# A change to a kernel

A Trainium2 kernel in raw Bass. Each change is traced through the code before it is run; then its result is given, and at the end why.

## The inputs

From the reference program:

~~~python
D_MODEL = 1024
BATCH = 1
SEQ = 1024
DEPTH = 1
GRID_W = 64
EPS = 1e-6
SSD_HEADS = 16
SSD_HEADDIM = 64
D_SSD = SSD_HEADS * SSD_HEADDIM
SSD_GROUPS = 4
SSD_HPG = SSD_HEADS // SSD_GROUPS
SSD_STATE = 128
SSD_CHUNK = 128
CONV_W = 5
D_XBC = D_SSD + 2 * SSD_GROUPS * SSD_STATE
NA_HEADS = 16
NA_HEADDIM = 64
D_NA = NA_HEADS * NA_HEADDIM
NA_KH = 8
NA_KW = 16
NA_QB = 16
NA_KB = NA_QB + NA_KW
PEER_HEADS = 8
PEER_NKEYS = 128
PEER_EXPERTS = PEER_NKEYS * PEER_NKEYS
PEER_TOPK = 16
PEER_DKEY = 256
PEER_DHALF = PEER_DKEY // 2
PEER_CHUNK = 128
IN_SIZES = (D_SSD, D_XBC, SSD_HEADS, SSD_HEADS, 3 * D_NA, D_MODEL, D_MODEL)
D_IN = sum(IN_SIZES)
IN_OFFSETS = [int(o) for o in np.cumsum(IN_SIZES)[:-1]]
kernel_name = "hybrid_ssd_natten_peer_block"
_drawn_inputs = setup_inputs
def setup_inputs(seed: int = 0) -> dict:
    key = jax.random.key(seed)
    ks = jax.random.split(key, 32)
    f32 = jnp.float32
    nrm = lambda k, shape, s: jax.random.normal(k, shape, f32) * s
    dt0 = jnp.exp(jax.random.uniform(ks[8], (DEPTH, 2, SSD_HEADS), f32) * (np.log(0.1) - np.log(0.001)) + np.log(0.001))
    dt_bias = dt0 + jnp.log(-jnp.expm1(-dt0))
    a_log = jnp.log(jax.random.uniform(ks[9], (DEPTH, 2, SSD_HEADS), f32, 1.0, 16.0))
    return {
        "x": nrm(ks[0], (BATCH, SEQ, D_MODEL), 1.0),
        "c": nrm(ks[1], (BATCH, D_MODEL), 1.0),
        "w_ada": nrm(ks[2], (DEPTH, D_MODEL, 6 * D_MODEL), D_MODEL ** -0.5),
        "b_ada": nrm(ks[3], (DEPTH, 6 * D_MODEL), 0.01),
        "norm1_g": 1.0 + nrm(ks[4], (DEPTH, D_MODEL), 0.05),
        "w_in": nrm(ks[5], (DEPTH, D_MODEL, D_IN), D_MODEL ** -0.5),
        "conv_w": nrm(ks[6], (DEPTH, CONV_W, D_XBC), CONV_W ** -0.5),
        "conv_b": nrm(ks[7], (DEPTH, D_XBC), 0.01),
        "dt_bias_f": dt_bias[:, 0],
        "dt_bias_b": dt_bias[:, 1],
        "a_log_f": a_log[:, 0],
        "a_log_b": a_log[:, 1],
        "d_skip": 1.0 + nrm(ks[10], (DEPTH, SSD_HEADS), 0.1),
        "ssd_norm_g": 1.0 + nrm(ks[11], (DEPTH, D_SSD), 0.05),
        "w_ssd_br": nrm(ks[12], (DEPTH, D_SSD, D_MODEL), D_SSD ** -0.5),
        "na_rpb": nrm(ks[13], (DEPTH, NA_HEADS, 2 * NA_KH - 1, 2 * NA_KW - 1), 0.1),
        "w_na_br": nrm(ks[14], (DEPTH, D_NA, D_MODEL), D_NA ** -0.5),
        "w_out": nrm(ks[15], (DEPTH, D_MODEL, D_MODEL), D_MODEL ** -0.5),
        "norm2_g": 1.0 + nrm(ks[16], (DEPTH, D_MODEL), 0.05),
        "peer_wq": nrm(ks[17], (DEPTH, D_MODEL, PEER_HEADS * PEER_DKEY), D_MODEL ** -0.5),
        "peer_keys": nrm(ks[18], (DEPTH, 2, PEER_NKEYS, PEER_DHALF), PEER_DHALF ** -0.5),
        "peer_u": nrm(ks[19], (DEPTH, PEER_EXPERTS, D_MODEL), D_MODEL ** -0.5),
        "peer_v": nrm(ks[20], (DEPTH, PEER_EXPERTS, D_MODEL), PEER_HEADS ** -0.5),
        "final_g": 1.0 + nrm(ks[21], (D_MODEL,), 0.05),
    }
def setup_inputs(seed=0):
    import zlib
    import numpy as np
    out = dict(_drawn_inputs(seed))
    spreads = {}
    factors = {'b_ada': 3.12, 'conv_b': 6.682, 'd_skip': 4.704, 'ssd_norm_g': 2.842, 'na_rpb': 4.343}
    for name, (base, spread) in spreads.items():
        noise = np.random.default_rng([zlib.crc32(name.encode()), seed]).standard_normal(out[name].shape)
        drawn = base * np.exp(spread * noise) if base else spread * noise
        out[name] = __import__('jax').numpy.asarray(drawn.astype(out[name].dtype))
    for name, factor in factors.items():
        out[name] = (out[name] * factor).astype(out[name].dtype)
    return out
~~~

## The kernel

This version passes the check below. Parts that the changes do not touch are left out, as marked.

~~~python
import numpy as np
import concourse.bass as bass
from concourse import mybir
from contextlib import ExitStack
P = 128
SEQ, DM = 1024, 1024
TT = SEQ // P
KD = DM // P
HALF = 512
GRID_W, GRID_H = 64, SEQ // 64
EPS = 1e-6
SSD_HEADS, HEADDIM, GROUPS, HPG, STATE = 16, 64, 4, 4, 128
# ... lines 13 to 15 left out
NA_HEADS, NA_KH, NA_KW = 16, 8, 16
PAIRS = NA_HEADS // 2
COL_Z, COL_XBC = 0, DM
COL_DT = COL_XBC + D_XBC
COL_QKV = COL_DT + 2 * SSD_HEADS
COL_GATES = COL_QKV + 3 * DM
MODS = 6 * DM
BIAS_ROWS, BIAS_COLS = 17, 128
BIAS_PAD = 48
PAD_ROWS = (BIAS_ROWS + 1) // 2
SLOTS = 16
MASKED = -1.0e30
PEER_HEADS, NKEYS, TOPK, DHALF = 8, 128, 16, 128
# ... lines 29 to 31 left out
EARLY = 2
SOON = 2
def build_program(nc, a, out):
    f32, f32r = mybir.dt.float32, mybir.dt.float32r
    def scratch(name, shape):
        return nc.dram_tensor(name, shape, f32).ap()
    mod_scr = scratch("mod_scr", [MODS])
    rpb_scr = scratch("rpb_scr", [NA_HEADS, BIAS_ROWS, GRID_W, GRID_W])
# ... lines 40 to 48 stand in the diff
    x_scr = scratch("x_scr", [SEQ, DM])
    state_scr = scratch("state_scr", [TT, 2, P, DM])
    bc_scr = scratch("bc_scr", [TT, 2, P, GROUPS * STATE])
    tab_scr = scratch("tab_scr", [TT, P, 6 * SSD_HEADS])
    mask_scr = scratch("mask_scr", [P, 4, P])
    late_ssd = (x_scr, state_scr, bc_scr, tab_scr, mask_scr)
    w_in = a["w_in"][0].rearrange("(k p) n -> p k n", p=P)
    top = ExitStack()
    with top:
        def opener(ctx):
            def sb(name, shape, dt=f32):
                return ctx.enter_context(nc.sbuf_tensor(name, shape, dt))
            return sb
        def banks(ctx, name, n):
            return ctx.enter_context(nc.psum_tensor(name, [P, n * HALF], f32))
        stored = nc.alloc_semaphore(name="out_stored")
        held = []
        def sem(name):
            held.append(nc.alloc_semaphore(name=name))
            return held[-1]
# ... lines 69 to 73 left out
        ident = sb("ident", [P, P])
        y_rstd = sb("y_rstd", [P, TT])
        mid = ExitStack()
        with mid:
# ... lines 78 to 84 left out
            BT = sbm("BT", [P, GROUPS, SEQ])
            CT = sbm("CT", [P, GROUPS, SEQ])
# ... lines 87 to 89 left out
            with front:
                n1 = [opener(front)(f"n1_{part}", [P, KD, SEQ], f32r) for part in ("hi", "lo")]
                cT = opener(front)("cT", [P, KD])
# ... lines 93 to 104 stand in the diff
    ident, upto, since, after, before, ones = consts
    ROWS = 3 * KD
    ctx = ExitStack()
    with ctx:
# ... lines 109 to 111 left out
        rows = sb("rowsA", [ROWS, P])
        cols = sb("colsA", [P, ROWS])
# ... lines 114 to 244 left out
def stage_project(nc, a, opener, banks, sem, w_in, ident, ones, n1, cT, X, BT, CT, dt, dA, mod_scr, rpb_scr):
# ... lines 246 to 248 left out
    RW, RS = 2, 2
# ... lines 250 to 252 left out
    with ctx:
# ... lines 254 to 269 left out
        AC = 4 * DM // XBC_BLOCKS
# ... lines 271 to 290 left out
        with nc.Block() as block:
# ... lines 292 to 454 left out
            def _(pe):
# ... lines 456 to 500 left out
                nc.tensor.transpose(ps_t[0:MB, 0:P], mod_cols[:, :], ident[:, :]).then_inc(rows_ps, 1)
def exact_products(nc, bank, stationary, moving, ks):
    for k in ks:
# ... lines 504 to 510 stand in the diff
    BLOCKS = [(3, i, COL_V + i * HALF, ACT.Copy, TT) for i in range(2)]
    BLOCKS += [(0, i, COL_Z + i * HALF, ACT.Silu, EARLY) for i in range(2)]
# ... lines 513 to 515 left out
    CB, KH = len(BLOCKS), KD // 2
    RP, RS = KD + KH, 4
    ctx = ExitStack()
    with ctx:
# ... lines 520 to 522 left out
        staged = sb("staged", [P, RS, HALF])
        ps = [banks(ctx, f"ps_z{i}", 1) for i in range(4)]
        s_w = [sem("z_w0"), sem("z_w1")]
        s_st = [sem(f"z_st{i}") for i in range(RS)]
# ... lines 527 to 534 left out
        with nc.Block() as block:
            @block.sync
            def _(sp):
                def load(u):
                    n, half = divmod(u, 2)
                    c0 = BLOCKS[n][2]
                    sp.dma_start(w[:, half, :, :], w_in[:, half * KH:(half + 1) * KH, c0:c0 + HALF]).then_inc(s_w[half], 16)
                load(0)
                load(1)
                for m, (n, t) in enumerate(items):
                    if n + 1 < CB and t in (0, 1):
# ... lines 546 to 554 stand in the diff
            def _(act):
                def split_hi(n, k):
# ... lines 557 to 562 left out
                for m, (n, t) in enumerate(items):
                    tiles = BLOCKS[n][4]
# ... lines 565 to 604 left out
    BLOCKS = 2 * KD
# ... lines 606 to 610 left out
        row = sb("qk_row", [P, 2, SEQ])
        bias = sb("bias", [P, 2, SLOTS, GRID_W])
# ... lines 613 to 700 left out
def stage_ssd(nc, a, opener, banks, sem, consts, X, BT, CT, dt, dA, zg_scr, y_rstd, y_scr, late_ssd):
    f32r = mybir.dt.float32r
    ALU, ACT = mybir.AluOpType, mybir.ActivationFunctionType
    ident, upto, since, after, before, ones = consts
    H, GP = SSD_HEADS, HPG * HEADDIM
# ... lines 706 to 709 left out
    with ctx:
# ... lines 711 to 758 left out
        with nc.Block() as block:
# ... lines 760 to 959 left out
            def _(pe):
# ... lines 961 to 1003 left out
                for u in range(UNITS):
# ... lines 1005 to 1025 left out
                    last.then_inc(y_mm, 1)
                    if u < TT - 1:
                        pe.wait_ge(xf_done, u + 1)
# ... lines 1029 to 1035 stand in the diff
    GRAIN_HEADS = 2
    GRAIN = GRAIN_HEADS * TOPK
    GRAINS = PICKS // GRAIN
    ALL_GRAINS = TT * GRAINS
    TOGETHER = P // GRAIN
    QUADS = 4
    QUAD = P // QUADS
    BATCHES = GRAIN // QUADS
    RT, RW, RG, RS, RQ, SETS, MIX, RP = 2, 2, 2, 3, 2, 3, 2, 3
    LANE_BANKS = 3
    ctx = ExitStack()
    with ctx:
# ... lines 1048 to 1055 left out
        n2 = sb("n2", [P, DM])
# ... lines 1057 to 1084 left out
        idxT = sb("idxT", [P, 2, GRAIN], u32)
        dots = sb("dots", [P, PICKS])
# ... lines 1087 to 1094 stand in the diff
        prod = sb("prod", [P, HALF])
        qrow = sb("qrow", [P, RQ, HALF])
# ... lines 1097 to 1099 left out
        rsum = sb("rsum", [P, 4])
        rinv = sb("rinv", [P, 2])
# ... lines 1102 to 1105 left out
        ps_l = banks(ctx, "ps_l", LANE_BANKS)
        s_small, s_rows, s_end_rows = sem("t_small"), sem("t_rows"), sem("t_endrows")
        small_mm, small_ev, gain_done = sem("t_smallmm"), sem("t_smallev"), sem("t_gain")
        p_mm, p_act, p_dve = sem("p_mm"), sem("p_act"), sem("p_dve")
        s_w = [sem(f"p_w{r}") for r in range(RW)]
        s_tok = [sem(f"p_tok{r}") for r in range(RT)]
        s_gin = [sem(f"p_gin{r}") for r in range(RG)]
        s_gst = [sem(f"p_gst{r}") for r in range(RS)]
        s_in = [sem(f"p_in{r}") for r in range(SETS)]
        s_xin = [sem(f"p_x{r}") for r in range(MIX)]
# ... lines 1116 to 1125 stand in the diff
        s_qs = [sem(f"f_qs{g}") for g in range(GRAINS)]
        s_n2in, s_back = sem("f_n2in"), sem("f_back")
# ... lines 1128 to 1135 left out
        first_row = [min(max(r - NA_KH // 2, 0), GRID_H - NA_KH) for r in range(GRID_H)]
        slot0 = [first_row[r] - r + NA_KH - 1 for r in range(GRID_H)]
        PASSES = tuple((t, t + 1) for t in range(0, TT, 2))
        ROWS = [tuple(range(2 * p[0], 2 * p[-1] + 2)) for p in PASSES]
        KEY0 = [first_row[rows[0]] // 2 * 2 for rows in ROWS]
        KEYS = [-(-(first_row[rows[-1]] + NA_KH - k0) // 2) for rows, k0 in zip(ROWS, KEY0)]
        BIAS0 = [min(slot0[r] for r in rows) for rows in ROWS]
        BIASES = [max(slot0[r] for r in rows) + NA_KH - b0 for rows, b0 in zip(ROWS, BIAS0)]
        def buffers(a_pass):
# ... lines 1145 to 1151 stand in the diff
                v = base[:, at:at + n]
                views.append(v.rearrange("p (a b) -> p a b", a=shape[0]) if len(shape) == 2 else
# ... lines 1154 to 1156 left out
        ATT = [buffers(p) for p in range(len(PASSES))]
# ... lines 1158 to 1169 left out
        M4 = M.rearrange("p (d h n) -> p d h n", d=2, h=HPG)
        x_scr, state_scr, bc_scr, tab_scr, mask_scr = late_ssd
# ... lines 1172 to 1181 stand in the diff
            jobs += [("mul", "out", c, t) for c in range(2) for t in tiles]
            jobs += [("norm1", t) for t in tiles]
# ... lines 1184 to 1194 left out
        def gate(tiles):
            return [("load", t) for t in tiles] + [("mul", "gate", c, t) for c in (4, 5, 0, 1, 2, 3) for t in tiles]
        def recur(tiles):
            jobs = []
            for i, t in enumerate(tiles):
                ends = [("smean", tiles[i - 1]), ("sroot", tiles[i - 1]), ("srstd", tiles[i - 1])] if i else []
                jobs += [("sload", t)] + ends + [("sprep", t)]
                for g in range(GROUPS):
                    jobs += [("sdec", t, g), ("soff", t, g), ("sy", t, g)]
# ... lines 1204 to 1210 stand in the diff
        JOBS = first
        for p in range(1, len(PASSES)):
            late = [t for t in PASSES[p] if t >= EARLY]
            recurrence, attention = recur(PASSES[p]), attend(p)
            JOBS = JOBS + (gate(late) if late else []) + recurrence[:-3] + attention[:1] + recurrence[-3:] + attention[1:] + merge(PASSES[p]) + prepare(PASSES[p])
            PASS_END.append(len(JOBS))
# ... lines 1217 to 1223 stand in the diff
        set_of, set_last, set_ready, set_jobs = {}, [], [], []
# ... lines 1225 to 1248 stand in the diff
                    tok_of[n] = tok_of[n - 1]
            if kind == "norm2":
# ... lines 1251 to 1269 left out
            if kind == "mul":
                what, c, t = job[1:]
                if not blocks or blocks[-1] != (what, c) or JOBS[n - 1][0] == "att":
                    blocks.append((what, c))
# ... lines 1274 to 1285 stand in the diff
                if what == "gate":
                    st_of[n] = len(st_jobs)
# ... lines 1288 to 1300 left out
        def evac_wait(engine, psum_no):
            by_dve, count = evac_of[psum_no]
            engine.wait_ge(p_dve if by_dve else p_act, count)
# ... lines 1304 to 1310 stand in the diff
            return sum(1 for i in range(f + 1) if i % SETS == f % SETS and JOBS[set_jobs[i]][0] == "load")
        def gate_col(c):
            return COL_GATES + c * HALF if c < 4 else COL_Z + (c - 4) * HALF
        BLOCK_SRC = dict(gate=lambda c: w_in[:, :, gate_col(c):gate_col(c) + HALF],
                         ssd=lambda c: a["w_ssd_br"][0].rearrange("(k p) n -> p k n", p=P)[:, :, c * HALF:(c + 1) * HALF],
                         na=lambda c: a["w_na_br"][0].rearrange("(k p) n -> p k n", p=P)[:, :, c * HALF:(c + 1) * HALF],
# ... lines 1317 to 1321 left out
        def load_block(sp, blk):
            first = [n for n in block_of if block_of[n] == blk][0]
            if blk >= RW:
# ... lines 1325 to 1332 stand in the diff
            sp.dma_start(w[:, blk % RW, :, :], BLOCK_SRC[what](c)).then_inc(s_w[blk % RW], 16)
        def load_tok(sp, g):
            what, t = tok_kind[g]
            if g >= RT:
# ... lines 1337 to 1344 stand in the diff
            what, c, t = JOBS[gin_jobs[g]][1:]
            sp.dma_start(gin[:, g % RG, :], zg_scr[1 if what == "ssd" else 2, t * P:(t + 1) * P, c * HALF:(c + 1) * HALF]).then_inc(s_gin[g % RG], 16)
        def load_n1(sp, n):
            f = set_of[n]
            t = JOBS[n][1]
            if f >= SETS:
                sp.wait_ge(p_mm, number[set_last[f - SETS]] + 1)
            cols = slice((t - EARLY) * P, (t - EARLY + 1) * P)
            sp.dma_start(inT[:, f % SETS, :, :], n1_scr[:, cols].rearrange("(k p) n -> p k n", p=P)).then_inc(s_in[f % SETS], 16)
# ... lines 1354 to 1360 stand in the diff
            for hh in range(2):
                part = slice(hh * HEADDIM, (hh + 1) * HEADDIM)
# ... lines 1363 to 1370 stand in the diff
                sp.wait_ge(p_mm, last_before[a_pass] + 1)
                sp.wait_ge(d_gated, 2 * a_pass)
            for p in range(RP):
                load_pair(sp, a_pass, p)
        def load_late(sp, t):
# ... lines 1376 to 1381 stand in the diff
                stored_wait(sp, st_of[JOBS.index(("mul", "gate", c, t))])
            rows = slice(t * P, (t + 1) * P)
# ... lines 1384 to 1391 left out
        def sp_job(sp, n):
            kind = JOBS[n][0]
            if kind == "att":
# ... lines 1395 to 1417 stand in the diff
                            load_block(sp, blk)
                        for g in [g for g in range(len(gin_jobs)) if gin_jobs[g] > n][:RG]:
# ... lines 1420 to 1426 left out
            if kind == "mul":
                blk = block_of[n]
                if n == block_last[blk] and blk + RW < len(blocks):
                    first = min(k for k in block_of if block_of[k] == blk + RW)
                    if not passes_between(n, first):
                        load_block(sp, blk + RW)
                if n in gin_of and gin_of[n] + RG < len(gin_jobs):
# ... lines 1434 to 1443 stand in the diff
                sp.dma_start(mix[:, t % MIX, :], a["x"][0, t * P:(t + 1) * P, :]).then_inc(s_xin[t % MIX], 16)
            if kind == "norm2":
                t = JOBS[n][1]
                rows = slice(t * P, (t + 1) * P)
# ... lines 1448 to 1466 left out
        def pe_job(pe, n, part):
# ... lines 1468 to 1482 left out
            if kind == "turn":
# ... lines 1484 to 1496 left out
                for k in range(4):
                    c0 = half * HALF + k * P
                    last = nc.tensor.transpose(bank[:, k * P:(k + 1) * P], src[:, c0:c0 + P], ident[:, :])
                last.then_inc(p_mm, 1)
            elif kind == "mul":
                what, c, t = JOBS[n][1:]
                blk, f = block_of[n], set_of[n]
                if part == 0:
# ... lines 1505 to 1510 stand in the diff
                    last = nc.tensor.matmul(bank, inT[:, f % SETS, k, :], w[:, blk % RW, k, :], start=(k == 0), stop=(k == KD - 1))
                if part == 3:
                    last.then_inc(p_mm, 1)
# ... lines 1514 to 1520 left out
            elif kind == "score":
# ... lines 1522 to 1524 left out
                for k in range(4):
                    last = nc.tensor.matmul(bank[:, k * P:(k + 1) * P], qcol[:, i % RQ, k, :], keysT[:, k % 2, :], start=True, stop=True)
                last.then_inc(p_mm, 1)
        def scores_bank(a_pass, u):
            return (acc if a_pass == 0 and u % 2 else ps_l)[:, 0:HALF]
        def values_bank(a_pass, u):
            return ps_n[:, 0:P] if a_pass == 0 and u % 2 else ps_l[:, HALF:HALF + P]
        def turned_bank(a_pass, u):
            return acc[:, HALF:] if a_pass == 0 and u % 2 else ps_l[:, 2 * HALF:3 * HALF]
        ps_a, ps_off, ps_cb, ps_y = ps_l[:, 0:HALF], ps_l[:, HALF:2 * HALF], ps_l[:, 2 * HALF:2 * HALF + P], ps_l[:, 2 * HALF + P:2 * HALF + P + GP]
        def pe_recur(pe, kind, t, g):
            u = (t - SOON) * GROUPS + g
            rows = slice(g * STATE, (g + 1) * STATE)
# ... lines 1538 to 1594 left out
        def dve_recur(v, kind, t, g):
# ... lines 1596 to 1637 left out
            elif kind == "srstd":
                v.wait_ge(d_root, k + 1)
                nc.vector.reciprocal(y_rstd[:, t:t + 1], ystat[:, k % 2:k % 2 + 1]).then_inc(d_rstd, 1)
# ... lines 1641 to 1647 stand in the diff
            if part == 0 and it < units:
                u = it
                p, i = divmod(u, nr)
                if u == 0:
                    pe.wait_ge(zeroed, a_pass + 1)
                    if a_pass:
# ... lines 1654 to 1688 stand in the diff
                nc.scalar.activation(PT[:, u % 2, :, :], turned_bank(a_pass, u).rearrange("p (b n) -> p b n", b=4), ACT.Copy).then_inc(pt_ev, 1)
            u = it
            if u < units:
                act.wait_ge(max_done, g0 + u + 1)
# ... lines 1693 to 1696 left out
        def act_job(act, n):
# ... lines 1698 to 1735 left out
            else:
# ... lines 1737 to 1742 left out
                if k >= RS:
                    stored_wait(act, k - RS)
                nc.scalar.activation(st[:, k % RS, :], bank, ACT.Copy if kind == "score" else ACT.Sigmoid if JOBS[n][2] < 4 else ACT.Silu).then_inc(p_act, 1)
# ... lines 1746 to 1752 stand in the diff
            if u < units:
                p, i = divmod(u, nr)
                g, s0 = g0 + u, slot0[rows[i]] - BIAS0[a_pass]
                v.wait_ge(qk_done, g + 1)
                if u >= 2:
                    v.wait_ge(pt_mm, g - 1)
# ... lines 1759 to 1777 stand in the diff
            v.wait_ge(p_chain, dve_links[0])
        def dve_job(v, n):
# ... lines 1780 to 1786 stand in the diff
                        v.wait_ge(s_keep[i], 16 * a_pass)
                nc.vector.memset(qd[0:HEADDIM, :, :, GRID_W:], 0.0)
                nc.vector.memset(qd[HEADDIM:, :, :, 0:GRID_W], 0.0).then_inc(zeroed, 1)
# ... lines 1790 to 1799 left out
            if kind == "norm2":
# ... lines 1801 to 1810 left out
                nc.vector.tensor_tensor(tok[:, g % RT, :], tok[:, g % RT, :], shift2[:, :], ALU.add).then_inc(p_norm, 1)
            if n in number and evac_at[n][0]:
                what, c, t = JOBS[n][1:]
# ... lines 1814 to 1820 stand in the diff
                    v.wait_ge(s_xin[t % MIX], 16 * (t // MIX + 1))
                    nc.vector.tensor_tensor(part, part, prod[:, :], ALU.add).then_inc(p_dve, 1)
# ... lines 1823 to 1837 stand in the diff
            def _(sp):
                sp.dma_start(qs[0:KD, DM:DM + P], a["ssd_norm_g"][0].rearrange("(k p) -> k p", p=P)).then_inc(s_small, 16)
                sp.dma_start(qs[:, DM + P:DM + 3 * P].rearrange("p (z d) -> p z d", z=2), a["peer_keys"][0].rearrange("z n d -> n z d")).then_inc(s_small, 16)
                sp_job(sp, 0)
                sp.dma_start(gate1[:, :], mod_scr[2 * DM:3 * DM].partition_broadcast(P)).then_inc(s_rows, 16)
                sp.dma_start(shift2[:, :], mod_scr[3 * DM:4 * DM].partition_broadcast(P)).then_inc(s_rows, 16)
                sp.dma_start(gain2[:, :], mod_scr[4 * DM:5 * DM].partition_broadcast(P)).then_inc(s_rows, 16)
# ... lines 1845 to 1850 stand in the diff
                    load_gin(sp, g)
                for n in range(1, FIRST2):
# ... lines 1853 to 1890 left out
        ROUTE_LEAD, ROUTE_STEP, SCORES_LEAD = 36, 4, 76
        PHASES = range(-1, TT + 1)
# ... lines 1893 to 1899 stand in the diff
            stop = p * len(PASSES[0]) * PICKS - PASS_MARGIN if p else FIRST_END
            gap, seen, cost = {}, set(), 0.0
# ... lines 1902 to 2239 left out
~~~

## The check

Each version is built for the chip and then run in the instruction-level simulator with its race detector on. The run must end, and the outputs must be finite and agree with the reference within bounds. A version can fail by a data race, a semaphore race, a deadlock, NaN or inf, wrong values, a read of memory that it has not written, or a refusal by the build. The simulator fills memory that was never written with NaN and refuses most reads of bytes that still belong to an earlier tile.

## Change 1, to the kernel above

~~~diff
--- before.py
+++ after.py
@@ -40,9 +40,9 @@
     rpm_scr = scratch("rpm_scr", [PAIRS, P, SLOTS * GRID_W])
     n1_scr = scratch("n1_scr", [DM, (TT - EARLY) * P])
     qk_scr = scratch("qk_scr", [2 * DM, SEQ])
-    zg_scr = scratch("zg_scr", [4, SEQ, DM])
+    zg_scr = scratch("zg_scr", [3, SEQ, DM])
+    v_scr = scratch("v_scr", [PAIRS, P, TT, P])
     y_scr = scratch("y_scr", [SEQ, DM])
-    na_scr = scratch("na_scr", [SEQ, DM])
     h_scr = scratch("h_scr", [SEQ, DM])
     n2_scr = scratch("n2_scr", [SEQ, DM])
     score_scr = scratch("score_scr", [SEQ, QW])
@@ -93,12 +93,12 @@
                 consts = (ident, upto, since, after, before, ones)
                 stage_condition(nc, a, opener, banks, sem, consts, X, BT, n1, cT, n1_scr)
                 stage_project(nc, a, opener, banks, sem, w_in, ident, ones, n1, cT, X, BT, CT, dt, dA, mod_scr, rpb_scr)
-                stage_gates(nc, opener, banks, sem, w_in, n1, zg_scr)
+                stage_gates(nc, opener, banks, sem, w_in, n1, zg_scr, v_scr)
                 stage_qk(nc, opener, banks, sem, w_in, n1, qk_scr, rpb_scr, rpm_scr)
             retire_semaphores()
             stage_ssd(nc, a, opener, banks, sem, consts, X, BT, CT, dt, dA, zg_scr, y_rstd, y_scr, late_ssd)
         retire_semaphores()
-        stage_tail(nc, a, opener, banks, sem, ident, mod_scr, rpm_scr, n1_scr, qk_scr, zg_scr, y_scr, na_scr, h_scr, n2_scr, score_scr,
+        stage_tail(nc, a, opener, banks, sem, ident, mod_scr, rpm_scr, n1_scr, qk_scr, zg_scr, v_scr, y_scr, h_scr, n2_scr, score_scr,
                    w_in, y_rstd, late_ssd, out, stored)
 def stage_condition(nc, a, opener, banks, sem, consts, xs, whole, n1, cT, n1_scr):
     ALU, ACT = mybir.AluOpType, mybir.ActivationFunctionType
@@ -504,7 +504,7 @@
         for n, (left, right) in enumerate(((0, 0), (0, 1), (1, 0))):
             last = nc.tensor.matmul(bank, stationary(left, k), moving(right, k), start=(k == 0 and n == 0), stop=(k == KD - 1 and n == 2))
     return last
-def stage_gates(nc, opener, banks, sem, w_in, n1, zg_scr):
+def stage_gates(nc, opener, banks, sem, w_in, n1, zg_scr, v_scr):
     f32r = mybir.dt.float32r
     ALU, ACT = mybir.AluOpType, mybir.ActivationFunctionType
     COL_V = COL_QKV + 2 * DM
@@ -546,9 +546,12 @@
                         sp.wait_ge(lo_done, n * KD + (t + 1) * KH)
                         load(2 * (n + 1) + t)
                     sp.wait_ge(act_done, m + 1)
-                    dst, half = BLOCKS[n][:2]
-                    sp.dma_start(zg_scr[dst, t * P:(t + 1) * P, half * HALF:(half + 1) * HALF],
-                                 staged[:, m % RS, :]).then_inc(s_st[m % RS], 16)
+                    what, half = BLOCKS[n][:2]
+                    dst, src = zg_scr[what % 3, t * P:(t + 1) * P, half * HALF:(half + 1) * HALF], staged[:, m % RS, :]
+                    if what == 3:
+                        dst = v_scr[half * PAIRS // 2:(half + 1) * PAIRS // 2, :, t, :].rearrange("r q n -> q r n")
+                        src = src.rearrange("q (r n) -> q r n", n=P)
+                    sp.dma_start(dst, src).then_inc(s_st[m % RS], 16)
                 for r in range(RS):
                     sp.wait_ge(s_st[r], 16 * len(range(r, len(items), RS)))
             @block.scalar
@@ -1029,7 +1032,7 @@
                         if u:
                             pe.wait_ge(fwd_done, u)
                         states(u, xf_state, fst_mm)
-def stage_tail(nc, a, opener, banks, sem, ident, mod_scr, rpm_scr, n1_scr, qk_scr, zg_scr, y_scr, na_scr, h_scr, n2_scr, score_scr, w_in, y_rstd, late_ssd, out, s_out):
+def stage_tail(nc, a, opener, banks, sem, ident, mod_scr, rpm_scr, n1_scr, qk_scr, zg_scr, v_scr, y_scr, h_scr, n2_scr, score_scr, w_in, y_rstd, late_ssd, out, s_out):
     u32, bf16 = mybir.dt.uint32, mybir.dt.bfloat16
     ALU, ACT, AX = mybir.AluOpType, mybir.ActivationFunctionType, mybir.AxisListType
     RU, RV, RI = 5, 12, 2
@@ -1087,8 +1090,8 @@
         weight = sb("weight", [P, PICKS])
         lane = sb("lane", [P, RW * KD * HALF + (SETS + MIX) * DM])
         w = lane[:, 0:RW * KD * HALF].rearrange("p (r k n) -> p r k n", r=RW, k=KD)
-        inT = lane[:, RW * KD * HALF:RW * KD * HALF + SETS * DM].rearrange("p (s k n) -> p s k n", s=SETS, k=KD)
-        mix = lane[:, RW * KD * HALF + SETS * DM:].rearrange("p (r d) -> p r d", d=DM)
+        mix = lane[:, RW * KD * HALF:RW * KD * HALF + MIX * DM].rearrange("p (r d) -> p r d", d=DM)
+        inT = lane[:, RW * KD * HALF + MIX * DM:].rearrange("p (s k n) -> p s k n", s=SETS, k=KD)
         tok = sb("tok", [P, RT, DM])
         gin = sb("gin", [P, RG, HALF])
         st = sb("st", [P, RS, HALF])
@@ -1116,10 +1119,10 @@
         s_keep = [sem(f"p_keep{r}") for r in range(MIX)]
         s_n2 = [sem(f"p_n2{r}") for r in range(RT)]
         p_mean, p_root, p_norm, p_chain = sem("p_mean"), sem("p_root"), sem("p_norm"), sem("p_chain")
-        s_pair, s_o = [sem(f"c_pair{r}") for r in range(RP)], [sem("c_out0"), sem("c_out1")]
-        zeroed, qk_done, s_read, max_done, exp_done_a, pt_mm, pt_ev, pv_done, o_done, rinv_done = (
+        s_pair = [sem(f"c_pair{r}") for r in range(RP)]
+        zeroed, qk_done, s_read, max_done, exp_done_a, pt_mm, pt_ev, pv_done, o_done, rinv_done, diag_done = (
             sem("c_zeroed"), sem("c_qk"), sem("c_sread"), sem("c_max"), sem("c_exp"), sem("c_ptmm"), sem("c_ptev"), sem("c_pv"), sem("c_o"),
-            sem("c_rinv"))
+            sem("c_rinv"), sem("c_diag"))
         s_late, d_rhs, d_dec, d_e, d_m, d_off, d_offr, d_y, d_yr, d_gated, d_sq, d_mean, d_root, d_rstd = (
             sem("e_late"), sem("e_rhs"), sem("e_dec"), sem("e_e"), sem("e_m"), sem("e_off"), sem("e_offr"), sem("e_y"), sem("e_yr"),
             sem("e_gated"), sem("e_sq"), sem("e_mean"), sem("e_root"), sem("e_rstd"))
@@ -1145,7 +1148,7 @@
             base = ring if a_pass == 0 else lane
             at, views = 0, []
             nr, nk = len(ROWS[a_pass]), KEYS[a_pass]
-            for shape in ((2, nr, P), (RP, nk * P), (RP, nr, P), (RP, 2 * nk - 1, P), (RP, BIASES[a_pass], GRID_W), (2, NA_KH * GRID_W), (2, 4, P)):
+            for shape in ((RP, nk * P), (RP, nr, P), (RP, nk, P), (RP, BIASES[a_pass], GRID_W), (2, NA_KH * GRID_W), (2, 4, P), (2, P)):
                 n = 1
                 for d in shape:
                     n *= d
@@ -1172,10 +1175,10 @@
         SH, GP = SSD_HEADS, HPG * HEADDIM
         LATE_LOADS = 9
         def merge(tiles):
-            jobs = [("turn", "y", t, half) for t in tiles for half in range(2)]
+            jobs = [("turn", "y", tiles[0], half) for half in range(2)]
+            jobs += [("mul", "na", c, t) for c in range(2) for t in tiles]
+            jobs += [("turn", "y", t, half) for t in tiles[1:] for half in range(2)]
             jobs += [("mul", "ssd", c, t) for c in range(2) for t in tiles]
-            jobs += [("turn", "na", t, half) for t in tiles for half in range(2)]
-            jobs += [("mul", "na", c, t) for c in range(2) for t in tiles]
             return jobs
         def prepare(tiles):
             jobs = [("turn", "mix", t, half) for t in tiles for half in range(2)]
@@ -1204,7 +1207,7 @@
                 jobs.append(("send", t))
             return jobs + [("smean", tiles[-1]), ("sroot", tiles[-1]), ("srstd", tiles[-1])]
         def attend(a_pass):
-            return [("open", a_pass)] + [("att", a_pass, it) for it in range(PAIRS * len(ROWS[a_pass]) + 2)]
+            return [("open", a_pass)] + [("att", a_pass, it) for it in range(PAIRS * len(ROWS[a_pass]) + 3)]
         first = attend(0) + merge(PASSES[0]) + prepare(PASSES[0])
         FIRST2 = first.index(("score", 0, 0)) + 1
         PASS_END = [len(first)]
@@ -1217,7 +1220,7 @@
         ALL_UNITS = [PAIRS * len(rows) for rows in ROWS]
         UNITS_BEFORE = [sum(ALL_UNITS[:p]) for p in range(len(PASSES))]
         OPEN_AT = [JOBS.index(("open", p)) for p in range(len(PASSES))]
-        CLOSE_AT = [JOBS.index(("att", p, ALL_UNITS[p] + 1)) for p in range(len(PASSES))]
+        CLOSE_AT = [JOBS.index(("att", p, ALL_UNITS[p] + 2)) for p in range(len(PASSES))]
         PSUM_KINDS = ("turn", "mul", "turnq", "score")
         number, evac_at, evac_of, bank_of = {}, {}, [], {}
         block_of, block_last, blocks = {}, [], []
@@ -1225,24 +1228,24 @@
         tok_of, tok_last, tok_kind = {}, [], []
         gin_of, gin_jobs, st_of, st_jobs, q_of = {}, [], {}, [], {}
         q_turned, q_scored = [], []
-        mix_job, out_job, norm_no, tile_set = {}, {}, {}, {}
+        mix_job, out_job, norm_no, tile_set, value_set = {}, {}, {}, {}, {}
         acts = dves = 0
         for n, job in enumerate(JOBS):
             kind = job[0]
-            if kind == "load" or (kind == "turn" and job[3] == 0):
-                t = job[1] if kind == "load" else job[2]
-                tile_set[t] = len(set_last)
-                set_last.append(None)
-                set_ready.append(None)
-                set_jobs.append(n)
+            if kind in ("load", "open") or (kind == "turn" and job[3] == 0):
+                for t in PASSES[job[1]] if kind == "open" else [job[1] if kind == "load" else job[2]]:
+                    (value_set if kind == "open" else tile_set)[t] = len(set_last)
+                    set_last.append(None)
+                    set_ready.append(None)
+                    set_jobs.append(n)
             if kind == "load":
                 set_of[n] = tile_set[job[1]]
             if kind == "turn":
                 set_of[n] = tile_set[job[2]]
-                if job[1] in ("y", "na") and job[3] == 0:
+                if job[1] == "y" and job[3] == 0:
                     tok_of[n] = len(tok_last)
                     tok_last.append(None)
-                    tok_kind.append(("late" if job[1] == "y" and job[2] >= SOON else job[1], job[2]))
+                    tok_kind.append(("late" if job[2] >= SOON else "y", job[2]))
                 if job[1] == "n2" and job[3] == 0:
                     tok_of[n] = len(tok_last) - 1
                 elif job[1] != "mix" and job[3] == 1:
@@ -1274,12 +1277,12 @@
                     block_last.append(None)
                 block_of[n] = len(blocks) - 1
                 block_last[-1] = n
-                set_of[n] = tile_set[t]
+                set_of[n] = (value_set if what == "na" else tile_set)[t]
                 set_last[set_of[n]] = n
                 if what in ("ssd", "na"):
                     gin_of[n] = len(gin_jobs)
                     gin_jobs.append(n)
-                if what == "na":
+                if what == "ssd":
                     mix_job[c, t] = n
                 if what == "out":
                     out_job[c, t] = n
@@ -1304,7 +1307,7 @@
         def stored_wait(engine, k):
             engine.wait_ge(s_gst[k % RS], 16 * (k // RS + 1))
         def tok_loads(g):
-            return sum(1 for i in range(g + 1) if i % RT == g % RT and tok_kind[i][0] in ("y", "na"))
+            return sum(1 for i in range(g + 1) if i % RT == g % RT and tok_kind[i][0] == "y")
         def tok_norms(g):
             return sum(1 for i in range(g + 1) if i % RT == g % RT and tok_kind[i][0] == "n2")
         def set_loads(f):
@@ -1325,8 +1328,6 @@
                 between = passes_between(block_last[blk - RW], first)
                 if between:
                     sp.wait_ge(o_done, sum(ALL_UNITS[:between[-1] + 1]))
-                    for i in range(2):
-                        sp.wait_ge(s_o[i], 16 * (between[-1] + 1) * PAIRS)
                 else:
                     sp.wait_ge(p_mm, number[block_last[blk - RW]] + 1)
             what, c = blocks[blk]
@@ -1337,8 +1338,7 @@
                 sp.wait_ge(p_mm, number[tok_last[g - RT]] + 1)
                 if tok_kind[g - RT][0] == "n2":
                     sp.wait_ge(s_n2[g % RT], 16 * tok_norms(g - RT))
-            src = y_scr if what == "y" else na_scr
-            sp.dma_start(tok[:, g % RT, :], src[t * P:(t + 1) * P, :]).then_inc(s_tok[g % RT], 16)
+            sp.dma_start(tok[:, g % RT, :], y_scr[t * P:(t + 1) * P, :]).then_inc(s_tok[g % RT], 16)
         def load_gin(sp, g):
             if g >= RG:
                 sp.wait_ge(p_dve, evac_at[gin_jobs[g - RG]][1])
@@ -1354,7 +1354,7 @@
         def pair_loads(a_pass, p):
             return a_pass * len(range(p % RP, PAIRS, RP)) + p // RP + 1
         def load_pair(sp, a_pass, p):
-            O, kT, qd, V, bias, S, PT = ATT[a_pass]
+            kT, qd, V, bias, S, PT, diag = ATT[a_pass]
             rows, nk, done = ROWS[a_pass], KEYS[a_pass], s_pair[p % RP]
             k0 = KEY0[a_pass] * GRID_W
             cols = slice(p * P, (p + 1) * P)
@@ -1363,8 +1363,7 @@
                 src = qk_scr[p * P + hh * HEADDIM:p * P + (hh + 1) * HEADDIM, rows[0] * GRID_W:(rows[-1] + 1) * GRID_W]
                 sp.dma_start(qd[part, p % RP, :, hh * GRID_W:(hh + 1) * GRID_W], src.rearrange("d (r q) -> d r q", q=GRID_W)).then_inc(done, 16)
             sp.dma_start(kT[:, p % RP, :], qk_scr[DM + p * P:DM + (p + 1) * P, k0:k0 + nk * P]).then_inc(done, 16)
-            sp.dma_start(V[:, p % RP, 0:nk, :], zg_scr[3, k0:k0 + nk * P, cols].rearrange("(t q) n -> q t n", q=P)).then_inc(done, 16)
-            sp.dma_start(V[:, p % RP, nk:, :], zg_scr[3, k0 + GRID_W:k0 + GRID_W + (nk - 1) * P, cols].rearrange("(t q) n -> q t n", q=P)).then_inc(done, 16)
+            sp.dma_start(V[:, p % RP, :, :], v_scr[p, :, KEY0[a_pass] // 2:KEY0[a_pass] // 2 + nk, :]).then_inc(done, 16)
             sp.dma_start(bias[:, p % RP, :, :], rpm_scr[p, :, :].rearrange("q (s k) -> q s k", s=SLOTS)[:, BIAS0[a_pass]:BIAS0[a_pass] + BIASES[a_pass], :]).then_inc(done, 16)
         def sp_start_att(sp, a_pass):
             if a_pass:
@@ -1376,6 +1375,8 @@
             k = t - SOON
             if t == PASSES[t // 2][0]:
                 sp.wait_ge(p_mm, last_before[t // 2] + 1)
+                for i in range(MIX):
+                    sp.wait_ge(s_keep[i], 16 * (t // 2))
             else:
                 sp.wait_ge(d_gated, k)
             for c in (4, 5) if t >= EARLY else ():
@@ -1395,23 +1396,10 @@
                 a_pass, it = JOBS[n][1:]
                 nr = len(ROWS[a_pass])
                 u = it - 2
-                if u >= 0 and u % nr == nr - 1:
-                    p = u // nr
-                    O = ATT[a_pass][0]
-                    sp.wait_ge(o_done, UNITS_BEFORE[a_pass] + u + 1)
-                    t0, t1 = PASSES[a_pass][0] * P, (PASSES[a_pass][-1] + 1) * P
-                    for hh in range(2):
-                        part = slice(hh * HEADDIM, (hh + 1) * HEADDIM)
-                        c0 = p * P + hh * HEADDIM
-                        sp.dma_start(na_scr[t0:t1, c0:c0 + HEADDIM].rearrange("(r q) n -> q r n", q=GRID_W),
-                                     O[part, p % 2, :, part]).then_inc(s_o[p % 2], 16)
-                    if p + RP < PAIRS:
-                        load_pair(sp, a_pass, p + RP)
-                if it == ALL_UNITS[a_pass] + 1:
-                    for i in range(2):
-                        sp.wait_ge(s_o[i], 16 * (a_pass + 1) * PAIRS)
-                    for g in [g for g in range(len(tok_kind)) if tok_kind[g][0] == "y" and tok_kind[g][1] in PASSES[a_pass]]:
-                        load_tok(sp, g)
+                if 0 <= u < ALL_UNITS[a_pass] and u % nr == nr - 1 and u // nr + RP < PAIRS:
+                    sp.wait_ge(pv_done, UNITS_BEFORE[a_pass] + u + 1)
+                    load_pair(sp, a_pass, u // nr + RP)
+                if it == ALL_UNITS[a_pass] + 2:
                     if a_pass:
                         sp_gates_stored(sp, a_pass)
                         for blk in [blk for blk in range(len(blocks)) if min(k for k in block_of if block_of[k] == blk) > n][:RW]:
@@ -1434,10 +1422,6 @@
                     g = gin_of[n] + RG
                     if not passes_between(n, gin_jobs[g]):
                         load_gin(sp, g)
-            if kind == "turn" and n in tok_of and JOBS[n][3] == 1:
-                g = tok_of[n] + RT
-                if g < len(tok_kind) and tok_kind[g][0] == "na":
-                    load_tok(sp, g)
             if kind == "turn" and JOBS[n][1] == "mix" and JOBS[n][3] == 1:
                 t = JOBS[n][2]
                 sp.wait_ge(p_mm, number[n] + 1)
@@ -1505,6 +1489,8 @@
                     pe.wait_ge(s_w[blk % RW], 16 * (blk // RW + 1))
                     if what == "gate":
                         pe.wait_ge(s_in[f % SETS], 16 * set_loads(f))
+                    elif what == "na":
+                        pe.wait_ge(o_done, UNITS_BEFORE[t // 2] + ALL_UNITS[t // 2])
                     else:
                         pe.wait_ge(p_act, set_ready[f])
                 for k in range(2 * part, 2 * part + 2):
@@ -1641,7 +1627,7 @@
         RECUR = ("sload", "sprep", "sdec", "soff", "sy", "send", "smean", "sroot", "srstd")
         def pe_attend(pe, n, part):
             a_pass, it = JOBS[n][1:]
-            O, kT, qd, V, bias, S, PT = ATT[a_pass]
+            kT, qd, V, bias, S, PT, diag = ATT[a_pass]
             rows, g0, units = ROWS[a_pass], UNITS_BEFORE[a_pass], ALL_UNITS[a_pass]
             nr, nk = len(rows), KEYS[a_pass]
             held = 2 if a_pass == 0 else 1
@@ -1654,35 +1640,56 @@
                         for b in range(LANE_BANKS):
                             evac_wait(pe, last_before[a_pass] - b)
                 if i == 0:
-                    pe.wait_ge(s_pair[p % RP], 96 * pair_loads(a_pass, p))
+                    pe.wait_ge(s_pair[p % RP], 80 * pair_loads(a_pass, p))
                 if u >= held:
                     pe.wait_ge(s_read, g0 + u - held + 1)
                 k0 = (first_row[rows[i]] - KEY0[a_pass]) * GRID_W
                 nc.tensor.matmul(scores_bank(a_pass, u), qd[:, p % RP, i, :], kT[:, p % RP, k0:k0 + HALF], start=True, stop=True).then_inc(qk_done, 1)
             u = it - 2
-            if part == 1 and u >= 0:
+            if part == 1 and 0 <= u < units:
                 p, i = divmod(u, nr)
                 pe.wait_ge(pt_ev, g0 + u + 1)
                 if u >= held:
                     pe.wait_ge(o_done, g0 + u - held + 1)
                 b0, odd = divmod(first_row[rows[i]] - KEY0[a_pass], 2)
-                for b in range(4):
-                    last = nc.tensor.matmul(values_bank(a_pass, u), PT[:, u % 2, b, :], V[:, p % RP, odd * nk + b0 + b, :], start=(b == 0), stop=(b == 3))
+                terms = [(slice(0, P), b, b0 + b) for b in range(odd, 4)]
+                if odd:
+                    terms = [(slice(GRID_W, P), 0, b0)] + terms + [(slice(0, GRID_W), 0, b0 + 4)]
+                for j, (keys, b, tile) in enumerate(terms):
+                    last = nc.tensor.matmul(values_bank(a_pass, u), V[keys, p % RP, tile, :], PT[keys, u % 2, b, :], start=(j == 0), stop=(j == len(terms) - 1))
                 last.then_inc(pv_done, 1)
             u = it - 1
             if part == 2 and 0 <= u < units:
+                odd = (first_row[rows[u % nr]] - KEY0[a_pass]) % 2
                 pe.wait_ge(exp_done_a, g0 + u + 1)
+                pe.wait_ge(diag_done, g0 + u + 1)
                 if u >= held:
                     pe.wait_ge(pt_ev, g0 + u - held + 1)
-                for b in range(4):
-                    last = nc.tensor.transpose(turned_bank(a_pass, u)[:, b * P:(b + 1) * P], S[:, u % 2, b * P:(b + 1) * P], ident[:, :])
+                turned = turned_bank(a_pass, u)
+                for b in range(odd, 4):
+                    c0 = b * P - odd * GRID_W
+                    last = nc.tensor.matmul(turned[:, b * P:(b + 1) * P], S[:, u % 2, c0:c0 + P], diag[:, u % 2, :], start=True, stop=True)
+                if odd:
+                    nc.tensor.matmul(turned[GRID_W:, 0:P], S[:, u % 2, 0:GRID_W], diag[:, u % 2, :], start=True, stop=True)
+                    last = nc.tensor.matmul(turned[0:GRID_W, 0:P], S[:, u % 2, HALF - GRID_W:], diag[:, u % 2, :], start=True, stop=True)
                 last.then_inc(pt_mm, 1)
         def act_attend(act, n):
             a_pass, it = JOBS[n][1:]
-            O, kT, qd, V, bias, S, PT = ATT[a_pass]
+            kT, qd, V, bias, S, PT, diag = ATT[a_pass]
             g0, units = UNITS_BEFORE[a_pass], ALL_UNITS[a_pass]
+            u = it - 3
+            if u >= 0:
+                p, i = divmod(u, len(ROWS[a_pass]))
+                f = value_set[PASSES[a_pass][i // 2]]
+                act.wait_ge(pv_done, g0 + u + 1)
+                if p == 0 and i % 2 == 0 and f >= SETS:
+                    act.wait_ge(p_mm, number[set_last[f - SETS]] + 1)
+                for hh in range(2):
+                    part = slice(hh * HEADDIM, (hh + 1) * HEADDIM)
+                    last = nc.scalar.activation(inT[part, f % SETS, p, i % 2 * GRID_W:(i % 2 + 1) * GRID_W], values_bank(a_pass, u)[part, part], ACT.Copy)
+                last.then_inc(o_done, 1)
             u = it - 2
-            if u >= 0:
+            if 0 <= u < units:
                 act.wait_ge(pt_mm, g0 + u + 1)
                 if u >= 2:
                     act.wait_ge(pv_done, g0 + u - 1)
@@ -1746,7 +1753,7 @@
         dve_links = [0]
         def dve_attend(v, n):
             a_pass, it = JOBS[n][1:]
-            O, kT, qd, V, bias, S, PT = ATT[a_pass]
+            kT, qd, V, bias, S, PT, diag = ATT[a_pass]
             rows, g0, units = ROWS[a_pass], UNITS_BEFORE[a_pass], ALL_UNITS[a_pass]
             nr = len(rows)
             u = it
@@ -1759,19 +1766,18 @@
                 nc.vector.scalar_tensor_tensor(out=S[:, u % 2, :], in0=scores_bank(a_pass, u), scalar=HEADDIM ** -0.5,
                                                in1=bias[:, p % RP, s0:s0 + NA_KH, :].rearrange("p s c -> p (s c)"),
                                                op0=ALU.mult, op1=ALU.add).then_inc(s_read, 1)
-                v.wait_ge(s_read, g + 1)
+            u = it - 1
+            if 0 <= u < units:
+                v.wait_ge(exp_done_a, g0 + u + 1)
+                nc.vector.reciprocal(rinv[:, u % 2:u % 2 + 1], rsum[:, u % 4:u % 4 + 1]).then_inc(rinv_done, 1)
+                v.wait_ge(rinv_done, g0 + u + 1)
+                if u >= 2:
+                    v.wait_ge(pt_mm, g0 + u - 1)
+                nc.vector.tensor_scalar(diag[:, u % 2, :], ident[:, :], rinv[:, u % 2:u % 2 + 1], None, ALU.mult).then_inc(diag_done, 1)
+            u = it
+            if u < units:
+                v.wait_ge(s_read, g0 + u + 1)
                 nc.vector.tensor_reduce(nmax[:, u % 2:u % 2 + 1], S[:, u % 2, :], AX.X, ALU.max, negate=True).then_inc(max_done, 1)
-            u = it - 2
-            if u >= 0:
-                p, i = divmod(u, nr)
-                g = g0 + u
-                v.wait_ge(exp_done_a, g + 1)
-                nc.vector.reciprocal(rinv[:, u % 2:u % 2 + 1], rsum[:, u % 4:u % 4 + 1]).then_inc(rinv_done, 1)
-                v.wait_ge(pv_done, g + 1)
-                v.wait_ge(rinv_done, g + 1)
-                if i == 0 and p >= 2:
-                    v.wait_ge(s_o[p % 2], 32 * (p // 2 + a_pass * PAIRS // 2))
-                nc.vector.tensor_scalar(O[:, p % 2, i, :], values_bank(a_pass, u), rinv[:, u % 2:u % 2 + 1], None, ALU.mult).then_inc(o_done, 1)
         def dve_link(v, ins):
             dve_links[0] += 1
             ins.then_inc(p_chain, 1)
@@ -1780,7 +1786,7 @@
             kind = JOBS[n][0]
             if kind == "open":
                 a_pass = JOBS[n][1]
-                qd = ATT[a_pass][2]
+                qd = ATT[a_pass][1]
                 if a_pass:
                     v.wait_ge(p_mm, last_before[a_pass] + 1)
                     for i in range(MIX):
@@ -1814,7 +1820,7 @@
                 bank = ps_l[:, bank_of[n] * HALF:(bank_of[n] + 1) * HALF]
                 part = mix[:, t % MIX, c * HALF:(c + 1) * HALF]
                 v.wait_ge(p_mm, number[n] + 1)
-                if what != "ssd":
+                if what != "na":
                     v.wait_ge(p_dve, evac_at[n][1] - 1)
                 if what == "out":
                     dve_link(v, nc.vector.tensor_tensor(prod[:, :], bank, gate1[:, c * HALF:(c + 1) * HALF], ALU.mult))
@@ -1823,15 +1829,15 @@
                 else:
                     g = gin_of[n]
                     v.wait_ge(s_gin[g % RG], 16 * (g // RG + 1))
-                    if what == "ssd":
+                    if what == "na":
                         if t >= MIX:
                             v.wait_ge(s_keep[t % MIX], 16 * (t // MIX))
+                        nc.vector.tensor_tensor(part, bank, gin[:, g % RG, :], ALU.mult).then_inc(p_dve, 1)
+                    else:
                         if t >= SOON:
                             v.wait_ge(d_rstd, t - SOON + 1)
-                        nc.vector.scalar_tensor_tensor(out=part, in0=bank, scalar=y_rstd[:, t:t + 1], in1=gin[:, g % RG, :],
-                                                       op0=ALU.mult, op1=ALU.mult).then_inc(p_dve, 1)
-                    else:
-                        dve_link(v, nc.vector.tensor_tensor(prod[:, :], bank, gin[:, g % RG, :], ALU.mult))
+                        dve_link(v, nc.vector.scalar_tensor_tensor(out=prod[:, :], in0=bank, scalar=y_rstd[:, t:t + 1], in1=gin[:, g % RG, :],
+                                                                   op0=ALU.mult, op1=ALU.mult))
                         nc.vector.tensor_tensor(part, part, prod[:, :], ALU.add).then_inc(p_dve, 1)
         with nc.Block() as block:
             @block.sync
@@ -1845,6 +1851,8 @@
                 sp.dma_start(qs[:, 0:DM], a["norm2_g"][0].partition_broadcast(P)).then_inc(s_rows, 16)
                 sp.dma_start(gate2[:, :], mod_scr[5 * DM:6 * DM].partition_broadcast(P)).then_inc(s_end_rows, 16)
                 sp.dma_start(final_g[:, :], a["final_g"].partition_broadcast(P)).then_inc(s_end_rows, 16)
+                for g in range(RT):
+                    load_tok(sp, g)
                 for blk in range(RW):
                     load_block(sp, blk)
                 for g in range(RG):
@@ -1893,7 +1901,7 @@
         PE_COST = dict(mul=0.66, turn=0.5, turnq=0.4, score=0.45, att=0.58, sdec=1.5, soff=1.2, sy=0.7)
         FIRST_END, PASS_MARGIN = 30, 12
         LATE_SLOTS = 8
-        GAP = dict(gate=10, sdec=LATE_SLOTS + 3, att=11, y=4, ssd=4, mix=2, n2=8, q=1)
+        GAP = dict(gate=10, sdec=LATE_SLOTS + 3, att=11, y=3, na=4, ssd=3, mix=2, n2=8, q=1)
         part_slot, job_slot = {}, {}
         begin, start = FIRST2, 0
         for p, end in enumerate(PASS_END):
~~~

### Trace

1. Hunks in order.
- Scratch: `zg_scr` goes 4 to 3 planes, `v_scr [PAIRS,P,TT,P]` is new, `na_scr` goes. Signatures follow.
- `stage_gates`: V blocks store to `v_scr`.
- `lane`: `mix` and `inT` swap places.
- Semaphores: `s_o` goes, `diag_done` is new. Attention buffers lose `O`, V shrinks to `nk`, `diag (2,P)` is added.
- `merge`: order is turn y t0, na muls, turn y of later tiles, ssd muls. `attend` has one more trip.
- Bookkeeping: `value_set` at "open"; tok kinds without na; `mix_job` is ssd.
- SP: tok loads at the start, no `s_o` waits, pair loads wait on `pv_done`, `load_late` waits on `s_keep`.
- PE: na waits on `o_done`; values are computed transposed; turns become matmuls with `diag`.
- ACT copies values into `inT`; DVE makes `diag`; na/ssd evacuations swap roles; GAP numbers change.

2. V through DRAM. `half * PAIRS // 2` gives 0 and 4, so block `half` writes pairs 0-3 or 4-7, `v_scr[.., q, t, n]`, from `staged` split as q (r n), 4x128=512. Both sides are [128,4,128]. The read is `v_scr[p, :, KEY0[a_pass] // 2:... + nk, :]`. KEY0 is 0,0,4,8 and KEYS 4,6,6,4, so tiles 0-3, 0-5, 2-7, 4-7: all within TT=8. For what=3, `what % 3` is 0, so the first slice is legal and then replaced. Printed uses of `zg_scr` are planes 0-2.

3. Pair semaphore. The loads are two qd, one kT, one V, one bias: 5x16=80, matching `80 * pair_loads`. Old: six, 96. Slot reuse waits `pv_done` for the pair's last unit. PE reads of kT and qd precede it, and bias was read before `s_read`, upstream of exp and PT. Closed.

4. Does the lane overlap harm `inT`? w is 8192 floats, mix 8192..10240, inT 10240..13312. Passes 1 and 2: kT 2304, qd 3840, V 6144, bias 7680, S 8704, PT 9728, diag 9984. Pass 3 (bias 11 slots): 1536, 3072, 4608, 6720, 7744, 8768, 9024. All end below 10240, so only w and mix are covered; pair DMAs end by 7680, inside w. Pass 0 is in `ring`, where O's 1024 and 1152 of V leave and 256 arrive, so it shrinks. DVE waits for mix stores at "open" via `s_keep`.

5. Key geometry, odd start. Pass 1 row 5: first_row 1, b0=0, odd=1. Scores cover 512 columns from key 64. Turned chunks b=1..3 take S columns 64,192,320, which are key tiles 1,2,3. S 0:64 goes to partitions 64..127 of chunk 0; S 448:512 goes to partitions 0..63. Terms are (64:128, b 0, tile 0), tiles 1-3 whole, (0:64, b 0, tile 4). Row 7: b0=1, last tile 5 < 6. Every partition of all four chunks is written before ACT copies PT. Correct.

6. PSUM bits. Turned matmuls all have `start=True, stop=True` and nothing accumulates; the Trainium skill's PSUM page says `first_mm` clears bits, not data, so earlier chunks survive. Values start on the first term, whose output spans all 128 partitions, then accumulate. Could the half-row terms collide in the bank? That page warns of different row tiles writing one bank at once. Rows 64-127 and rows 0-63 are separated by three whole-array matmuls, so the two disjoint half-row matmuls are not adjacent. Operands share start partitions 64 or 0. A 64-column output at partition 64 is a legal column position.

7. Values. Output = V.T @ PT: partitions are head dims, columns are queries of two heads. `values_bank[part, part]` takes the matching head, and ACT writes `inT[part, f, p, i%2*64..]`: feature p*128+dim, as w_na_br's (k p), and token row i%2 of tile i//2. Row scaling: S.T @ diag multiplies query column by rinv, as the old O scaling did.

8. Handshake of one trip, it=10, held=1. PE part 0 needs s_read of unit 9 (DVE it 9). Part 1 needs pt_ev of 8 and o_done of 7; ACT it 10 does 7 first (pv at PE it 9), then PT of 8 (pt_mm at PE it 9). Part 2 needs exp 9 (ACT it 9) and diag 9 (DVE it 10, after its scores, which need PE part 0). ACT's exp 10 needs max 10, after diag 9. No cycle. Last trips: it=32 does turn 31's consumers, PT 30 was it 32-... corrected: it=32 runs diag 31, PT 30, values 30; it=33 runs PT 31, values 31; it=34 runs copy 31. `units + 3` trips cover 0..34, and each branch is guarded.

9. Reuse. diag[u%2] waits pt_mm >= g0+u-1, unit u-2 done. S waits `g - 1`, the same. PT waits pv of u-2. rsum has four slots, and exp u follows max u, which follows the reciprocal of u-1. nmax[u%2] is rewritten after exp u-1. rinv's RAW has its own `rinv_done` wait, which the VectorE page requires.

10. inT sets, SETS=3. Pass 0: values 0,1; y t0 2; y t1 3 (slot 0); mix 4,5; n2 6,7. Set 3 reuses slot 0 after na of t0, and na precedes that turn in `merge`. Set 4 follows na t1, set 5 follows ssd t0, set 6 follows ssd t1. Pass 1: loads 8,9, values 10,11, y 12,13. ACT waits `set_last[f - SETS]` at p=0, i=0 and 2: sets 7 and 8, both before the open. The per-pass count is still eight. Whether the turn's ACT waits on its old set is in lines left out, but it is indexed generically by set.

11. Removed chain. Formerly pass 0's tok loads came after `s_o`; now they are at the start. Does the first turn then overwrite a values bank ACT still reads? Lines 1468-1482 are left out. In passes 1-3 y was "late", never loaded by SP after attention, so `s_tok` could not have been the order there; the generic wait must lie in the unchanged code, and `o_done` still marks the final read of each values bank. tok 0 and 1 are exactly the two early y tiles, RT=2, and `y_scr` is complete from the prior stage.

12. Blocks and evacuation. na0, na1 are loaded first, matching the new order. Passes 1-3 wait `o_done` for all units, which implies all PE reads of lane. na writes `part` first, with the `s_keep` wait moved to it; ssd then waits `p_dve` of the earlier evacuations, uses `prod` through `dve_link`, and adds. `mix_job` is the ssd job, so the mix turn waits for the final sum. gin order follows jobs, planes 1 and 2 chosen by `what`.

13. `load_late` adds `s_keep >= 16 * (t // 2)`: t=2 gives 16, one store per mix slot from pass 0, the count that "open" already uses. This covers late SSD buffers now lying on mix rather than inT. Their layout is left out; those past 10240 would meet inT, whose readers `p_mm last_before` covers, and value copies come only after `diag_done`.

14. Forecast: no fault met. The riskiest new access is ACT's copy into `inT` and PE's na read of it; `pe.wait_ge(o_done, UNITS_BEFORE + ALL_UNITS)` closes it, and slot reuse is closed by the `set_last` wait. Residual risk is the unseen bank wait after attention and the schedule numbers.

Verdict before the run: it passes the check (chance of passing: 81 in 100).

### Result

The version failed with a data race.

~~~text
PsumBankConflict: PSUM bank conflict (core 0): PE WRITE(ps_l) and the earlier PE WRITE(ps_l) both use PSUM bank 6, partitions 0-31, and nothing orders them: the earlier instruction is PE instruction #3627 and engine PE is only synchronized with PE instructions through #3625. PSUM collision: two Tensor Engine matmuls from different row tiles (stationary operands at SBUF partitions 64 and 0, tiling mode 64x128) write the same PSUM bank quadrant (partitions 0-127 and 0-127) without ordering. The PE array runs different row tiles of one tiling mode concurrently; on trn2 this is NRT error 1004 (PSUM_COLLISION) at 4 or more fp32 columns per matmul and silently wrong sums at 1-2 columns.
Prior Instruction I-26815 :  PE Matmult wait:S[c_o]>=33 out=[dt.float32@ps_l_set+512:[[1536, 128], [1, 128]]] in=[dt.float32@lane_set+861184:[[13312, 64], [1, 128]], dt.float32@lane_set+855808:[[13312, 64], [1, 128]]] start_tensor_calc=True stop_tensor_calc=False tile_size=(64, 128) tile_position=(64, 0) 
Current Instruction I-26819 :  PE Matmult out=[dt.float32@ps_l_set+512:[[1536, 128], [1, 128]]] in=[dt.float32@lane_set+9216:[[13312, 64], [1, 128]], dt.float32@lane_set+4352:[[13312, 64], [1, 128]]] start_tensor_calc=False stop_tensor_calc=True tile_size=(64, 128) tile_position=(0, 0)  update:S[c_pv]++1
~~~

## Trying a fix

The message names two PE writes of `ps_l` columns 512 to 639, bank 6. The wait `c_o>=33` is pass 1, unit 1: g0 32, row 5, first_row 1, odd. The prior matmul reads `V[64:128]` tile 0 and the current one `V[0:64]` tile 4, row tiles 64 and 0 of one 64x128 mode. The new `terms` line places three whole-array matmuls between them, but queue order is no ordering across row tiles of one tiling mode that write the same bank and quadrant; step 6 raised this hazard and wrongly dismissed it. The last half must wait for completion of the first. A PE semaphore on the first half, waited for before the last, supplies that and keeps the shared V tiles. The turned halves contract over all 128 partitions and write disjoint quadrants, so they need no change.

~~~diff
--- before.py
+++ after.py
@@ -1121,4 +1121,5 @@
         p_mean, p_root, p_norm, p_chain = sem("p_mean"), sem("p_root"), sem("p_norm"), sem("p_chain")
         s_pair = [sem(f"c_pair{r}") for r in range(RP)]
+        half_done, halves = sem("c_half"), [0]
         zeroed, qk_done, s_read, max_done, exp_done_a, pt_mm, pt_ev, pv_done, o_done, rinv_done, diag_done = (
             sem("c_zeroed"), sem("c_qk"), sem("c_sread"), sem("c_max"), sem("c_exp"), sem("c_ptmm"), sem("c_ptev"), sem("c_pv"), sem("c_o"),
@@ -1657,5 +1658,10 @@
                     terms = [(slice(GRID_W, P), 0, b0)] + terms + [(slice(0, GRID_W), 0, b0 + 4)]
                 for j, (keys, b, tile) in enumerate(terms):
+                    if odd and j == len(terms) - 1:
+                        pe.wait_ge(half_done, halves[0])
                     last = nc.tensor.matmul(values_bank(a_pass, u), V[keys, p % RP, tile, :], PT[keys, u % 2, b, :], start=(j == 0), stop=(j == len(terms) - 1))
+                    if odd and j == 0:
+                        halves[0] += 1
+                        last.then_inc(half_done, 1)
                 last.then_inc(pv_done, 1)
             u = it - 1
~~~

The wait names the completion of the first half, so the last half is ordered after it. The counter rises only where the increment is attached, and each later increment follows the wait on PE, so no count is ambiguous and no cycle arises. One unit and the next are ordered by `o_done`. One semaphore is added where the change had removed one on balance. The main risk is a second fault in passes 1 to 3, which the stop hid. Chance of passing: 77 in 100.

The patched version failed with a data race.

~~~text
RaceCondition: Single-core race (core 0)
WRITE(lane) without proper synchronization with prior op READ(lane) which is DVE instruction #3267, but this WRITE is only synchronized with DVE instructions through #3266.
Prior Instruction I-23113 : DVE TensorTensor wait:S[e_yr]>=24 out=[dt.float32@tok_set+1024:[[2048, 128], [1, 1024]]] in=[dt.float32@tok_set+1024:[[2048, 128], [1, 1024]], dt.float32@lane_set+1024:[[13312, 128], [1, 1024]]] op=AluOpType.mult  update:S[e_gated]++1
Current Instruction I-23117 : DVE Memset wait:S[p_keep1]>=48 out=[dt.float32@lane_set+1600:[[13312, 64], [128, 12], [1, 64]]] mode=Const constant=0 
~~~

### A second try, on top of the first

The first fault is gone: the run passes the half-row terms and meets a second one it hid. DVE #3267 gates the late tile, reads lane 1024 to 2047 and raises `e_gated`; the "open" memset then writes qd from lane 1600. `p_keep1>=48` makes it pass 3, where kT takes 3*4*128 = 1536 floats, so the second head's half starts at 1600. Dropping O from `buffers` moved qd down by 1024; it had started at 2560. "open" directly follows the last "send", and DVE program order does not by itself order the write after that read. `sp_start_att` already waits `d_gated` for its loads; the memset needs the same wait. `wait:S[e_yr]>=24` marks the sixth gated tile, so 2 * 3 = 6 counts it.

~~~diff
--- before.py
+++ after.py
@@ -1795,4 +1795,5 @@
                 qd = ATT[a_pass][1]
                 if a_pass:
+                    v.wait_ge(d_gated, 2 * a_pass)
                     v.wait_ge(p_mm, last_before[a_pass] + 1)
                     for i in range(MIX):
~~~

The wait orders both memsets after the named read, and through the gated tile after the earlier recurrence work that feeds it. Both sends precede "open" in the job list, so the count is reachable and no deadlock follows; later increments come after the wait on the same engine. In passes 1 and 2 qd starts at 2304, above the named range. What remains is a late buffer in pass 3 with a reader outside that chain, or a fault in the last pass. Chance of passing: 80 in 100.

The patched version passed the check.

The passing run confirms both waits together; the first hunk ran alone and got past the PSUM message, the second never ran without it, and the patched version was not run on a chip. Both cure their faults and keep the change. What goes is the last half-row matmul's freedom to issue before the first completes, and the memset's to start before the gating completes; in passes 1 and 2, with `qd` at 2304, the named range does not ask for that. The lines that gate a tile and raise `d_gated` are left out: the count of one per tile is taken from the message's `e_yr>=24` and the printed `sp.wait_ge(d_gated, k)`, and what else the wait orders in the recurrence cannot be read here.

## Why change 1 failed

The PSUM page leaves ordering between row tiles on one bank to software. Before the change each values matmul took all 128 partitions of `PT` and `V`, so one row tile did all the writing.

The second rule is the race detector's: a VectorE write over bytes that an earlier VectorE instruction reads must be ordered after it by a wait, direct or through another engine, or by an explicit drain. Before the change `O` kept pass 3's `qd` clear of the gated range. Whether a chip would let the memset overtake that read was not run.

On a chip the hazard is real in kind (error 1004 or wrong sums). Whether these two would overlap, with three whole-array matmuls between them, is not run; the TensorE page says matmuls start and complete in order, yet PSUM's row-tile warning stands.

The trace in hindsight. Step 6 named the exact hazard, then closed it with "separated by three whole-array matmuls, so the two disjoint half-row matmuls are not adjacent". Distance on the PE queue was taken as order.

Step 4 listed where each buffer ends and treated DVE's "open" as covered by `s_keep`, which counts the stores of `mix`, not the late tile's read. Step 13 weighed the late SSD buffers against `inT` and `mix`, not against the moved `qd`.

Step 8's "it=32 does turn 31's consumers" was muddled, and the step corrects it in the same line: its corrected list holds, and it=32 also turns unit 31. Step 10's "The per-pass count is still eight" holds for pass 0 only: by its own numbering each later pass has two "load" sets as well, ten in all, though that count too is unchanged.

To carry over. When two matmuls of one tiling mode use different row tiles, as those at partitions 64 and 0 do here, and write the same bank and 32-partition quadrant, look for a wait, direct or through another engine, or an explicit drain that orders them; matmuls placed between them are neither. When the layout of a shared region changes, recheck every buffer that moved against the last readers and writers of its new bytes, on the same engine too.
